# FFN prologue: place of one weight-slab split (ScalarE high part, VectorE low part) relative to the second step's gate, product and hidden hand-over

A Trainium2 kernel in raw Bass, reviewed for correctness before it was run.

## The reference

~~~python
import jax, jax.numpy as jnp
from jax import lax
import numpy as np
D_MODEL = 1024
BATCH = 1
SEQ = 256
DEPTH = 2
D_FF = 2816
D_MIX = D_MODEL
POOL_CH = D_MIX // 2
POOL_WINDOWS = (2, 4, 8, 16)
POOL_GROUPS = len(POOL_WINDOWS)
POOL_GC = POOL_CH // POOL_GROUPS
CONV_CH = D_MIX - POOL_CH
CONV_WIDTH = 31
AB_IN = POOL_CH + 2 * CONV_CH
SGU_CH = D_MIX
SGU_HEADS = 8
SGU_HC = SGU_CH // SGU_HEADS
CHUNK = 128
N_EVEN = (DEPTH + 1) // 2
N_ODD = DEPTH // 2
EPS = 1e-6
kernel_name = "hybrid_pool_conv_sgu_macaron"
def rms_norm(x, g):
    xf = x.astype(jnp.float32)
    y = xf * lax.rsqrt(jnp.mean(xf * xf, axis=-1, keepdims=True) + EPS)
    return (y * g.astype(jnp.float32)).astype(x.dtype)
def layer_norm(x, g, b):
    xf = x.astype(jnp.float32)
    mu = jnp.mean(xf, axis=-1, keepdims=True)
    var = jnp.mean(jnp.square(xf - mu), axis=-1, keepdims=True)
    y = (xf - mu) * lax.rsqrt(var + EPS)
    return (y * g.astype(jnp.float32) + b.astype(jnp.float32)).astype(x.dtype)
def swiglu_ffn(x, w_in, w_out):
    gate, up = jnp.split(x @ w_in, 2, axis=-1)
    return (jax.nn.silu(gate) * up) @ w_out
def pool_mixer(u, w, b, scale):
    bsz, t_len, _ = u.shape
    csum = jnp.cumsum(u.astype(jnp.float32), axis=1)
    pos = jnp.arange(t_len, dtype=jnp.int32)
    means = []
    for g, win in enumerate(POOL_WINDOWS):
        cg = csum[..., g * POOL_GC:(g + 1) * POOL_GC]
        shifted = jnp.pad(cg[:, :t_len - win], ((0, 0), (win, 0), (0, 0)))
        count = jnp.minimum(pos + 1, win).astype(jnp.float32)[None, :, None]
        means.append((cg - shifted) / count)
    pooled = jnp.concatenate(means, axis=-1).astype(u.dtype) - u
    pooled = pooled.reshape(bsz, t_len, POOL_GROUPS, POOL_GC)
    mixed = jnp.einsum('btgc,gcd->btgd', pooled, w) + b
    return mixed.reshape(bsz, t_len, POOL_CH) * scale
def conv_module(h, conv_w, conv_b, ln_g, ln_b):
    a, gate = jnp.split(h, 2, axis=-1)
    g = a * jax.nn.sigmoid(gate)
    y = lax.conv_general_dilated(
        g, conv_w[:, None, :], window_strides=(1,), padding=((CONV_WIDTH - 1, 0),),
        dimension_numbers=('NWC', 'WIO', 'NWC'), feature_group_count=CONV_CH) + conv_b
    return jax.nn.silu(layer_norm(y, ln_g, ln_b))
def pool_conv_mixer(xn, w_in, pool_w, pool_b, pool_scale, conv_w, conv_b, ln_g, ln_b, w_out):
    h = xn @ w_in
    ya = pool_mixer(h[..., :POOL_CH], pool_w, pool_b, pool_scale)
    yb = conv_module(h[..., POOL_CH:], conv_w, conv_b, ln_g, ln_b)
    return jnp.concatenate([ya, yb], axis=-1) @ w_out
def sgu_mixer(xn, w_in, ln_g, ln_b, w_s, b_s, w_out):
    bsz, t_len, _ = xn.shape
    z = jax.nn.gelu(xn @ w_in, approximate=False)
    u, v = jnp.split(z, 2, axis=-1)
    v = layer_norm(v, ln_g, ln_b)
    v = v.reshape(bsz, t_len // CHUNK, CHUNK, SGU_HEADS, SGU_HC)
    mask = jnp.tril(jnp.ones((CHUNK, CHUNK), dtype=w_s.dtype))
    w_masked = w_s * mask
    v = jnp.einsum('hst,bnthc->bnshc', w_masked, v) + b_s.T[None, None, :, :, None]
    v = v.reshape(bsz, t_len, SGU_CH)
    return (u * v) @ w_out
def setup_inputs(seed: int = 0) -> dict:
    key = jax.random.key(seed)
    ks = iter(jax.random.split(key, 32))
    def nrm(shape, scale):
        return jax.random.normal(next(ks), shape, jnp.float32) * scale
    def gain(shape):
        return 1.0 + nrm(shape, 0.05)
    return {
        "x": nrm((BATCH, SEQ, D_MODEL), 1.0),
        "ffn1_norm": gain((DEPTH, D_MODEL)),
        "ffn1_w_in": nrm((DEPTH, D_MODEL, 2 * D_FF), D_MODEL ** -0.5),
        "ffn1_w_out": nrm((DEPTH, D_FF, D_MODEL), D_FF ** -0.5),
        "mix_norm": gain((DEPTH, D_MODEL)),
        "ffn2_norm": gain((DEPTH, D_MODEL)),
        "ffn2_w_in": nrm((DEPTH, D_MODEL, 2 * D_FF), D_MODEL ** -0.5),
        "ffn2_w_out": nrm((DEPTH, D_FF, D_MODEL), D_FF ** -0.5),
        "ab_w_in": nrm((N_EVEN, D_MODEL, AB_IN), D_MODEL ** -0.5),
        "pool_w": nrm((N_EVEN, POOL_GROUPS, POOL_GC, POOL_GC), POOL_GC ** -0.5),
        "pool_b": nrm((N_EVEN, POOL_GROUPS, POOL_GC), 0.02),
        "pool_scale": 0.5 + nrm((N_EVEN, POOL_CH), 0.05),
        "conv_w": nrm((N_EVEN, CONV_WIDTH, CONV_CH), CONV_WIDTH ** -0.5),
        "conv_b": nrm((N_EVEN, CONV_CH), 0.02),
        "conv_ln_g": gain((N_EVEN, CONV_CH)),
        "conv_ln_b": nrm((N_EVEN, CONV_CH), 0.02),
        "ab_w_out": nrm((N_EVEN, D_MIX, D_MODEL), D_MIX ** -0.5),
        "sgu_w_in": nrm((N_ODD, D_MODEL, 2 * SGU_CH), D_MODEL ** -0.5),
        "sgu_ln_g": gain((N_ODD, SGU_CH)),
        "sgu_ln_b": nrm((N_ODD, SGU_CH), 0.02),
        "sgu_w": nrm((N_ODD, SGU_HEADS, CHUNK, CHUNK), CHUNK ** -0.5),
        "sgu_b": 1.0 + nrm((N_ODD, SGU_HEADS, CHUNK), 0.05),
        "sgu_w_out": nrm((N_ODD, SGU_CH, D_MODEL), SGU_CH ** -0.5),
        "final_norm": gain((D_MODEL,)),
    }
def reference(x, ffn1_norm, ffn1_w_in, ffn1_w_out, mix_norm, ffn2_norm, ffn2_w_in, ffn2_w_out,
              ab_w_in, pool_w, pool_b, pool_scale, conv_w, conv_b, conv_ln_g, conv_ln_b, ab_w_out,
              sgu_w_in, sgu_ln_g, sgu_ln_b, sgu_w, sgu_b, sgu_w_out, final_norm):
    for i in range(DEPTH):
        x = x + 0.5 * swiglu_ffn(rms_norm(x, ffn1_norm[i]), ffn1_w_in[i], ffn1_w_out[i])
        xn = rms_norm(x, mix_norm[i])
        if i % 2 == 0:
            j = i // 2
            y = pool_conv_mixer(xn, ab_w_in[j], pool_w[j], pool_b[j], pool_scale[j],
                                conv_w[j], conv_b[j], conv_ln_g[j], conv_ln_b[j], ab_w_out[j])
        else:
            j = i // 2
            y = sgu_mixer(xn, sgu_w_in[j], sgu_ln_g[j], sgu_ln_b[j], sgu_w[j], sgu_b[j], sgu_w_out[j])
        x = x + y
        x = x + 0.5 * swiglu_ffn(rms_norm(x, ffn2_norm[i]), ffn2_w_in[i], ffn2_w_out[i])
    return rms_norm(x, final_norm)
_drawn_inputs = setup_inputs
def setup_inputs(seed=0):
    import zlib
    import numpy as np
    out = dict(_drawn_inputs(seed))
    spreads = {}
    factors = {'pool_b': 7.805,
     'conv_b': 3.172,
     'conv_ln_b': 6.462,
     'sgu_ln_g': 3.727,
     'sgu_ln_b': 8.0,
     'sgu_b': 3.485}
    for name, (base, spread) in spreads.items():
        noise = np.random.default_rng([zlib.crc32(name.encode()), seed]).standard_normal(out[name].shape)
        drawn = base * np.exp(spread * noise) if base else spread * noise
        out[name] = __import__('jax').numpy.asarray(drawn.astype(out[name].dtype))
    for name, factor in factors.items():
        out[name] = (out[name] * factor).astype(out[name].dtype)
    return out
~~~

## The kernel before

This version passed the check below.

Parts that the change does not touch are left out, as marked.

~~~python
from contextlib import ExitStack
import concourse.bass as bass
from concourse import mybir
ALU = mybir.AluOpType
ACT = mybir.ActivationFunctionType
F32 = mybir.dt.float32
F32R = mybir.dt.float32r
I32 = mybir.dt.int32
P = 128
EPS = 1e-6
POOL_WINDOWS = (2, 4, 8, 16)
WARM_UP = 4
SLAB = 2048
WIDTH = 256
WIDE = 512
RAW = 3
RING = 6
def at(count, per, i):
    return count if i is None else i * per + count
def hybrid_trunk(nc, x, ffn1_norm, ffn1_w_in, ffn1_w_out, mix_norm, ffn2_norm, ffn2_w_in, ffn2_w_out,
                 ab_w_in, pool_w, pool_b, pool_scale, conv_w, conv_b, conv_ln_g, conv_ln_b, ab_w_out,
                 sgu_w_in, sgu_ln_g, sgu_ln_b, sgu_w, sgu_b, sgu_w_out, final_norm, out):
    _, T, D = x.shape
    TT = T // P
    KD = D // P
    FF = ffn1_w_out.shape[1]
    STEPS = FF // WIDTH
    POOL_CH = pool_scale.shape[1]
    CONV_CH = conv_b.shape[1]
    TAPS = conv_w.shape[1]
    CT = CONV_CH // P
    G = len(POOL_WINDOWS)
    HEADS = sgu_w.shape[1]
    HALF = D // 2
# ... lines 35 to 53 left out
    TOTAL = base[-1]
# ... lines 55 to 66 left out
    with ExitStack() as ctx:
        def sb(name, shape, dt=F32):
            return ctx.enter_context(nc.sbuf_tensor(name, shape, dt))
        def sem(name):
            return ctx.enter_context(nc.semaphore(name))
# ... lines 72 to 99 left out
        ROOTS = 2 * (len(stages) + 1) + 2
        CONSTS = 11
        ga = ctx.enter_context(nc.psum_tensor("ga", [P, 2, T], F32))
        ub = ctx.enter_context(nc.psum_tensor("ub", [P, 2, T], F32))
        row = [b[:, :, :].rearrange("p a b -> p (a b)") for b in (ga, ub)]
        acc = [[ctx.enter_context(nc.psum_tensor(f"acc{t}{h}", [P, HALF], F32)) for h in range(2)]
               for t in range(TT)]
        tp = [ctx.enter_context(nc.psum_tensor(f"tp{b}", [P, 512], F32)) for b in range(2)]
        LEAD = TAPS - 1
# ... lines 109 to 127 left out
        EARLY, PE_TAPS, SEEDS = 10, 21, 8
        PAIRS = (TAPS - SEEDS - 1) // 2
# ... lines 130 to 142 left out
        DIAGS = 2 * KD
# ... lines 144 to 146 left out
        TURNS = STEPS - 1
        Q = 32
# ... lines 149 to 436 left out
        def _(act):
# ... lines 438 to 442 left out
                act.wait_ge(raw_landed[n % RAW], at(32 * (n // RAW + 1), 32 * RING // RAW, i))
                if n >= RING:
                    act.wait_ge(slab_used, at(n - RING + 1, RING, i))
                act.activation(w_hi[:, n % RING, :], raw[:, n % RAW, :], ACT.Copy).then_inc(hi_split, 1)
            def split_to(n):
                nonlocal nxt
                while nxt <= min(n, TOTAL - 1):
                    split(nxt)
                    nxt += 1
            def norm(k, t, ahead=0):
                for h in range(2):
                    act.wait_ge(x_ready, 4 * (k - 1) + 2 * t + h + 1)
                    act.activation(xs[:, t, h * HALF:(h + 1) * HALF], xres[:, t, h * HALF:(h + 1) * HALF],
                                   ACT.Square, scale=float(D) ** -0.5,
                                   accum_out=ms[:, t, h:h + 1]).then_inc(ms_ready, 1)
                split_to(ahead)
                for h in range(2):
                    n = small[("norm", k, t, h)]
                    act.wait_ge(small_full, n + 1)
                    act.activation(xn_hi[:, 4 * h:4 * h + 4, t * P:(t + 1) * P],
                                   tp[n % 2][:, :].rearrange("p (c t) -> p c t", c=4), ACT.Copy)\
                        .then_inc(xn_hi_ready, 1)
            def piece(n, lo, hi, landed):
                act.wait_ge(landed, 32)
                act.activation(w_hi[:, n, lo:hi], raw[:, n, lo:hi], ACT.Copy)\
                    .then_inc(hi_split if hi == SLAB else hi_piece, 1)
            def square(t, h):
                act.wait_ge(x_landed[t][h], 16)
                c = slice(h * HALF, (h + 1) * HALF)
                act.activation(xs[:, t, c], xres[:, t, c], ACT.Square, scale=float(D) ** -0.5,
                               accum_out=ms[:, t, h:h + 1]).then_inc(ms_ready, 1)
            def chunk_hi(c, t, bank, a):
                return act.activation(xn_hi[:, c, t * P:(t + 1) * P], bank[:, a * P:(a + 1) * P], ACT.Copy,
                                      scale=gain_cols[:, c:c + 1])
            def pair_hi(t, p):
                act.wait_ge(pair_full, 2 * t + p + 1)
                chunk_hi(2 * p, t, acc[t][p], 0)
                chunk_hi(2 * p + 1, t, acc[t][p], 1).then_inc(first_hi, 1)
            def second_hi(t):
                n = small[("norm", 0, t, 1)]
                act.wait_ge(small_full, n + 1)
                for a in range(3):
                    chunk_hi(4 + a, t, tp[n % 2], a)
                chunk_hi(7, t, tp[n % 2], 3).then_inc(first_hi, 1)
            def opening():
                nonlocal nxt
                square(0, 0)
                act.wait_ge(gain_cols_ready, 1)
                pair_hi(0, 0)
                piece(0, 0, 512, early_landed[0])
                pair_hi(0, 1)
                piece(0, 512, 1024, early_landed[0])
                piece(0, 1024, 1536, raw_landed[0])
                piece(0, 1536, 2048, raw_landed[0])
                square(1, 0)
                pair_hi(1, 0)
                pair_hi(1, 1)
                second_hi(0)
                piece(1, 0, 1024, early_landed[1])
                piece(1, 1024, 2048, raw_landed[1])
                second_hi(1)
                square(0, 1)
                piece(2, 0, 1024, raw_landed[2])
                gate_rows(0, 0, 0, 0, ACT.Silu, scaled=True)
                piece(2, 1024, 2048, raw_landed[2])
                square(1, 1)
                split(3)
                gate_rows(1, 0, 0, 0, ACT.Silu, scaled=True)
                nxt = 4
            def final(t):
                last = len(stages)
                for h in range(2):
                    act.wait_ge(x_ready, 4 * (last - 1) + 2 * t + h + 1)
                    c, o = slice(h * HALF, (h + 1) * HALF), (2 * t + h) * HALF
                    act.activation(scratch[:, o:o + HALF], xres[:, t, c], ACT.Square, scale=float(D) ** -0.5,
                                   accum_out=ms[:, t, h:h + 1]).then_inc(ms_ready, 1)
                act.wait_ge(gained, 2 * t + 2)
                act.wait_ge(rstd_ready, ROOTS - 1 + t)
                act.activation(xs[:, t, HALF:], xs[:, t, HALF:], ACT.Copy, scale=rstd[:, t:t + 1])\
                    .then_inc(scaled[1], 1)
            def gate(n, f, func, i=None, per=2):
                act.wait_ge(slab_used, at(n + 1, RING, i))
                if f:
                    act.wait_ge(ub_free, at(f, per, i))
                act.activation(sgh[:, 0, :, :], ga[:, :, :], func).then_inc(ga_free, 1)
            def gate_rows(t, n, r, f, func, i=None, per=2, scaled=False):
                if t == 0:
                    act.wait_ge(first_rows, at(r + 1, per, i))
                else:
                    act.wait_ge(slab_used, at(n + 2, RING, i))
                if f:
                    act.wait_ge((ga_free, ub_free)[t], at(f, per, i))
                if scaled:
                    if n == 0:
                        act.wait_ge(rstd_ready, t + 1)
                    act.activation(sgh[:, 0, t, :], row[t][:, 0:WIDTH], func, scale=rstd[:, t:t + 1])\
                        .then_inc(gated, 1)
                else:
                    act.activation(sgh[:, 0, t, :], row[t][:, 0:WIDTH], func).then_inc(gated, 1)
            def hidden_hi(slot, n, d, i=None):
                act.wait_ge(slab_used, at(n, RING, i))
                act.wait_ge(turn_landed, at(64 * d, 128, i))
                act.activation(by_quarters(act_hi, slot), turn, ACT.Copy).then_inc(h_hi_done, 1)
            def last_hi(count):
                act.wait_ge(hidden_full, count)
                act.activation(act_hi[:, 4:6, :], tp[0][:, :].rearrange("p (j t) -> p j t", j=2),
                               ACT.Copy).then_inc(h_hi_done, 1)
            for k, (kind, *_) in enumerate(stages):
                b, f = base[k], fill0[k]
                if k == 0:
                    opening()
                else:
                    norm(k, 0, b + {"ffn": 2, "mix0": 1, "mix1": 3}[stages[k - 1][0]])
                    split_to(b)
                    norm(k, 1)
                    split_to(b + (1 if kind == "ffn" else 3))
                r, e = unit0[k], ffn0[k]
                if kind == "ffn":
                    late = k == 0
                    if k:
                        gate_rows(0, b, r, f, ACT.Silu)
                        split_to(b + 3)
                        gate_rows(1, b, r, f, ACT.Silu)
                    d = e // STEPS * TURNS
                    split_to(b + 5)
                    split_to(b + 6)
                    for t in range(TT):
                        gate_rows(t, b + 2, r + 1, f + 1, ACT.Silu, scaled=late)
                    hidden_hi(0, b + 2, d + 1)
                    split_to(b + 7)
                    with act.Fori(0, (STEPS - 3) // 2) as i:
                        for j in range(2):
                            n, s = b + 4 + 3 * j, 2 + j
                            hidden_hi(1 - j, n, d + s, i)
                            split(n + 4, i)
                            for t in range(TT):
                                gate_rows(t, n, r + s, f + s, ACT.Silu, i, scaled=late)
                            split(n + 5, i)
                            split(n + 6, i)
                    nxt += 3 * (STEPS - 3)
                    n, s = b + 4 + 3 * (STEPS - 3), STEPS - 1
                    hidden_hi(1, n, d + s)
                    split_to(n + 4)
                    for t in range(TT):
                        gate_rows(t, n, r + s, f + s, ACT.Silu, scaled=late)
                    last_hi(e // STEPS + 1)
                    split_to(n + 6)
                elif kind == "mix0":
                    gate_rows(0, b, r, f, ACT.Sigmoid)
                    gate_rows(1, b, r, f, ACT.Sigmoid)
                    split_to(b + 4)
                    n = small[("hidden", k)]
                    act.wait_ge(small_full, n + 1)
                    act.wait_ge(consts, CONSTS)
                    act.activation(conv_in[:, 0:2, LEAD:], tp[n % 2][:, :].rearrange("p (j t) -> p j t", j=2),
                                   ACT.Copy).then_inc(small_free, 1)
                    split_to(b + 5)
                    def build_taps(lo, hi):
                        for m in range(lo, hi):
                            if m >= DIAGS:
                                act.wait_ge(tap_used, m - DIAGS + 1)
                            c, q = pe_taps[m]
                            act.activation(tap_diag(m), ident[:, :], ACT.Copy, scale=taps[:, c, q:q + 1])\
                                .then_inc(tap_built, 1)
                    def multiply(lo, hi):
                        for m in range(lo, hi):
                            n, a = (m - 1) // 2, (m - 1) % 2
                            if n >= len(products) and a == 0:
                                act.wait_ge(added, n - len(products) + 1)
                            to = products[n % len(products)][:, a, :] if m else pair_sums[:, 1, :]
                            q = SEEDS + m
                            act.activation(to, conv_in[:, CT - 1, q:q + T], ACT.Copy,
                                           scale=taps[:, CT - 1, q:q + 1]).then_inc(product_ready, 1)
                    def rows_out(t):
                        if t == 0:
                            act.wait_ge(first_rows, r + 2)
                        else:
                            act.wait_ge(slab_used, b + 6)
                        act.activation(u[:, t, :], row[t], ACT.Copy).then_inc((ga_free, ub_free)[t], 1)
                    def pooled_out(j):
                        n = small[("pooled", j)]
                        act.wait_ge(small_full, n + 1)
                        act.activation(pooled[:, 2 * j:2 * j + 2, :],
                                       tp[n % 2][:, :].rearrange("p (g t) -> p g t", g=2), ACT.Copy)\
                            .then_inc(small_free, 1)
                    def pool_out(j):
                        n = small[("pool", j)]
                        act.wait_ge(small_full, n + 1)
                        for a, done in ((0, mixed_ready), (1, small_free)):
                            g = 2 * j + a
                            act.activation(mixed[:, g, :], tp[n % 2][:, a * T:(a + 1) * T], ACT.Identity,
                                           bias=pool_bias[:, g:g + 1], scale=cols[:, 1, g:g + 1]).then_inc(done, 1)
                        act.wait_ge(mixed_ready, j + 1)
                        act.wait_ge(small_free, n + 1)
                        act.activation(act_hi[:, 2 * j:2 * j + 2, :], mixed[:, 2 * j:2 * j + 2, :], ACT.Copy)\
                            .then_inc(mix_hi, 1)
                    gate(b + 2, f + 1, ACT.Sigmoid)
                    split_to(b + 6)
                    act.wait_ge(cols_ready, 1)
                    build_taps(0, 8)
                    split_to(b + 7)
                    build_taps(8, DIAGS)
                    act.activation(warm[:, :], ident[:, 0:1], ACT.Silu)
                    split_to(b + 8)
                    act.wait_ge(ub_free, f + 2)
                    multiply(0, 5)
                    rows_out(0)
                    multiply(5, 9)
                    rows_out(1)
                    multiply(9, 13)
                    pooled_out(0)
                    multiply(13, 15)
                    pooled_out(1)
                    multiply(15, 19)
                    pool_out(0)
                    build_taps(DIAGS, PE_TAPS)
                    multiply(19, 21)
                    pool_out(1)
                    multiply(21, 2 * PAIRS + 1)
                    split_to(b + 9)
                    for j in range(2):
                        act.wait_ge(yc_ready, j + 1)
                        act.activation(sq[:, 2 * j:2 * j + 2, :], yc[:, 2 * j:2 * j + 2, :], ACT.Square)\
                            .then_inc(sq_ready, 1)
                    split_to(b + 10)
                    for c in range(CT):
                        if c < 2:
                            act.wait_ge(yn_ready, 1)
                        else:
                            act.wait_ge(small_free, small["spread"] + 1)
                        act.activation(sq[:, c, :], y[:, c, :], ACT.Silu, bias=cols[:, 4, c:c + 1],
                                       scale=cols[:, 3, c:c + 1]).then_inc(post_ready, 1)
                        if c % 2:
                            act.wait_ge(post_ready, c + 1)
                            act.activation(act_hi[:, 3 + c:5 + c, :], sq[:, c - 1:c + 1, :], ACT.Copy)\
                                .then_inc(mix_hi, 1)
                    split_to(b + 11)
                else:
                    for j in range(2):
                        for t in range(TT):
                            if t == 0:
                                act.wait_ge(first_rows, r + j + 1)
                            else:
                                act.wait_ge(slab_used, b + 2 * j + 2)
                            act.wait_ge(small_full, small[("norm", k, 1, 1)] + 1)
                            act.activation(xs[:, t, j * WIDE:(j + 1) * WIDE], row[t], ACT.Gelu)\
                                .then_inc((ga_free, ub_free)[t], 1)
                            split_to(b + (4, 7, 8, 9)[2 * j + t])
                    act.wait_ge(mix1_landed, 16 * 3)
                    for j in range(4):
                        bank, free = ((ga, ga_free), (ub, ub_free))[j % 2]
# ... lines 694 to 705 left out
        def _(dve):
# ... lines 707 to 773 left out
                                             op0=ALU.mult, op1=ALU.add).then_inc(x_ready, 1)
                dve.wait_ge(gain_landed[last % 2], gain_count(last))
                for h in range(2):
                    dve.wait_ge(x_ready, 4 * (last - 1) + 2 * t + h + 1)
                    c = slice(h * HALF, (h + 1) * HALF)
                    dve.tensor_tensor(xs[:, t, c], xres[:, t, c], gain[:, last % 2, c], ALU.mult)\
                        .then_inc(gained, 1)
                dve.wait_ge(ms_ready, 4 * last + 2 * t + 2)
                root_wait(dve.tensor_scalar(ms_eps[:, t:t + 1], ms[:, t, 0:1], ms[:, t, 1:2], EPS,
                                            ALU.add, ALU.add))
                dve.wait_ge(gained, 2 * t + 1)
                dve.tensor_scalar(xs[:, t, 0:HALF], xs[:, t, 0:HALF], rstd[:, t:t + 1], None, ALU.mult)\
                    .then_inc(scaled[0], 1)
            def piece(n, lo, hi, count):
                if hi == SLAB:
                    dve.wait_ge(hi_split, count)
                else:
                    dve.wait_ge(hi_piece, count)
                dve.tensor_tensor(w_lo[:, n, lo:hi], raw[:, n, lo:hi], w_hi[:, n, lo:hi].bitcast(F32),
                                  ALU.subtract).then_inc(lo_split if hi == SLAB else lo_piece, 1)
            def chunk_lo(c, t, bank, a):
                tok = slice(t * P, (t + 1) * P)
                return dve.scalar_tensor_tensor(out=xn_lo[:, c, tok], in0=bank[:, a * P:(a + 1) * P],
                                                scalar=gain_cols[:, c:c + 1], in1=xn_hi[:, c, tok].bitcast(F32),
                                                op0=ALU.mult, op1=ALU.subtract)
            def pair_lo(t, p):
                dve.wait_ge(first_hi, 2 * t + p + 1)
                chunk_lo(2 * p, t, acc[t][p], 0)
                chunk_lo(2 * p + 1, t, acc[t][p], 1).then_inc(first_lo, 1)
            def second_lo(t):
                n = small[("norm", 0, t, 1)]
                dve.wait_ge(first_hi, 5 + t)
                for a in range(3):
                    chunk_lo(4 + a, t, tp[n % 2], a)
                chunk_lo(7, t, tp[n % 2], 3).then_inc(small_free, 1)
            def mean_eps(t, squares):
                nonlocal roots
                roots += 1
                dve.wait_ge(ms_ready, squares)
                dve.tensor_scalar(ms_eps[:, t:t + 1], ms[:, t, 0:1], ms[:, t, 1:2], EPS, ALU.add, ALU.add)\
                    .then_inc(eps_ready, 1)
            def opening():
                nonlocal nxt
                dve.wait_ge(gain_turned, 1)
                dve.tensor_copy(gain_cols[:, :], row[1][:, 0:KD]).then_inc(gain_cols_ready, 1)
                dve.wait_ge(gain_cols_ready, 1)
                pair_lo(0, 0)
                piece(0, 0, 512, 1)
                pair_lo(0, 1)
                piece(0, 512, 1024, 2)
                piece(0, 1024, 1536, 3)
                piece(0, 1536, 2048, 1)
                pair_lo(1, 0)
                pair_lo(1, 1)
                second_lo(0)
                piece(1, 0, 1024, 4)
                piece(1, 1024, 2048, 2)
                second_lo(1)
                mean_eps(0, 3)
                piece(2, 0, 1024, 5)
                product_rows(0, 0, scaled=True)
                to_blocks(0, 0)
                piece(2, 1024, 2048, 3)
                mean_eps(1, 4)
                product_rows(1, 0, scaled=True)
                to_blocks(1, 0)
                nxt = 3
            def product(n, f, out):
                dve.wait_ge(slab_used, n + 1)
                dve.wait_ge(ga_free, f + 1)
                dve.tensor_tensor(out, ub[:, :, :], sgh[:, 0, :, :], ALU.mult).then_inc(ub_free, 1)
            def product_rows(t, g, turned=0, i=None, scaled=False):
                if turned and t == 0:
                    dve.wait_ge(hidden_full, turned)
                dve.wait_ge(gated, at(g + t + 1, 4, i))
                if scaled:
                    if g == 0:
                        dve.wait_ge(rstd_ready, t + 1)
                    dve.scalar_tensor_tensor(out=sgh[:, 1, t, :], in0=row[t][:, WIDTH:WIDE],
                                             scalar=rstd[:, t:t + 1], in1=sgh[:, 0, t, :], op0=ALU.mult,
                                             op1=ALU.mult).then_inc((ga_free, ub_free)[t], 1)
                else:
                    dve.tensor_tensor(sgh[:, 1, t, :], row[t][:, WIDTH:WIDE], sgh[:, 0, t, :], ALU.mult)\
                        .then_inc((ga_free, ub_free)[t], 1)
            def to_blocks(t, f, i=None):
                dve.wait_ge((ga_free, ub_free)[t], at(f + 1, 2, i))
                dve.transpose(blocks[:, :, :, t, :].rearrange("p b c j -> p c b j"),
                              sgh[:, 1, t, :].rearrange("p (c i b) -> p c b i", c=2, b=4))\
                    .then_inc(blocks_ready, 1)
            def hidden_lo(slot, e, i=None):
                dve.wait_ge(h_hi_done, at(e + 1, 2, i))
                dve.tensor_tensor(by_quarters(act_lo, slot), turn, by_quarters(act_hi, slot).bitcast(F32),
                                  ALU.subtract).then_inc(h_done, 1)
            def last_lo(e):
                dve.wait_ge(h_hi_done, e + 1)
                dve.tensor_tensor(act_lo[:, 4:6, :], tp[0][:, :].rearrange("p (j t) -> p j t", j=2),
                                  act_hi[:, 4:6, :].bitcast(F32), ALU.subtract).then_inc(h_done, 1)
            def shares():
                dve.wait_ge(consts, CONSTS)
                for g, w in enumerate(POOL_WINDOWS):
                    dve.tensor_scalar(share[:, g, :], cnt_i[:, :], float(w), None, ALU.min)\
                        .then_inc(share_done, 1)
                dve.wait_ge(share_done, G)
                dve.reciprocal(share[:, :, :], share[:, :, :]).then_inc(share_done, 1)
                dve.wait_ge(share_done, G + 1)
                dve.tensor_copy(window[:, :, 0, 0:16], share[:, :, :]).then_inc(share_done, 1)
            for k, (kind, *_) in enumerate(stages):
                b, f, e = base[k], fill0[k], ffn0[k]
                if k == 0:
                    opening()
                else:
                    norm(k, 0, b + {"ffn": 2, "mix0": 1, "mix1": 3}[stages[k - 1][0]])
                    split_to(b)
                    norm(k, 1)
                    split_to(b + (1 if kind == "ffn" else 3))
                g = gated0[k]
                if kind == "ffn":
                    late = k == 0
                    if k:
                        product_rows(0, g, e // STEPS)
                        to_blocks(0, f)
                        split_to(b + 3)
                        product_rows(1, g)
                        to_blocks(1, f)
                    split_to(b + 5)
                    split_to(b + 6)
                    for t in range(TT):
                        product_rows(t, g + 2, scaled=late)
                    hidden_lo(0, e)
                    for t in range(TT):
                        to_blocks(t, f + 1)
                    split_to(b + 7)
                    with dve.Fori(0, (STEPS - 3) // 2) as i:
                        for j in range(2):
                            n, s = b + 4 + 3 * j, 2 + j
                            hidden_lo(1 - j, e + 1 + j, i)
                            split(n + 4, i)
                            for t in range(TT):
                                product_rows(t, g + 2 * s, 0, i, late)
                                to_blocks(t, f + s, i)
                            split(n + 5, i)
                            split(n + 6, i)
                    nxt += 3 * (STEPS - 3)
                    if k == 0:
                        shares()
                        n = small["taps"]
                        dve.wait_ge(small_full, n + 1)
                        dve.tensor_copy(taps[:, :, :],
                                        tp[n % 2][:, 0:CT * TAPS].rearrange("p (c k) -> p c k", c=CT))\
                            .then_inc(small_free, 1)
                        n = small["columns"]
                        dve.wait_ge(small_full, n + 1)
                        dve.tensor_copy(cols[:, :, :], tp[n % 2][:, 0:5 * CT].rearrange("p (r c) -> p r c", c=CT))\
                            .then_inc(small_free, 1)
                        dve.wait_ge(small_free, n + 1)
                        dve.tensor_tensor(pool_bias[:, :], cols[:, 0, :], cols[:, 1, :], ALU.mult)\
                            .then_inc(cols_ready, 1)
                    n, s = b + 4 + 3 * (STEPS - 3), STEPS - 1
                    hidden_lo(1, e + s - 1)
                    split_to(n + 4)
                    for t in range(TT):
                        product_rows(t, g + 2 * s, scaled=late)
                    last_lo(e + s)
                    split_to(n + 6)
                elif kind == "mix0":
                    product_rows(0, g, e // STEPS)
                    product_rows(1, g)
                    split_to(b + 4)
                    last = {}
                    def tap(i):
                        c, q = dve_taps[i]
                        end = {0: TAPS, 1: TAPS, 2: TAPS - PE_TAPS, 3: SEEDS}[c] - 1
                        to = y[:, c, :] if q == end else tap_sum[c]
                        if q == 0:
                            ins = dve.tensor_scalar(to, conv_in[:, c, 0:T], taps[:, c, 0:1],
                                                    cols[:, 2, c:c + 1], ALU.mult, ALU.add)
                        else:
                            dve.wait_ge(conv_step, last[c])
                            ins = dve.scalar_tensor_tensor(out=to, in0=conv_in[:, c, q:q + T],
                                                           scalar=taps[:, c, q:q + 1], in1=tap_sum[c],
                                                           op0=ALU.mult, op1=ALU.add)
                        ins.then_inc(conv_step, 1)
                        last[c] = i + 1
                    dve.wait_ge(small_free, small[("hidden", k)] + 1)
                    for i in range(2 * EARLY):
                        tap(i)
                    product(b + 3, f + 1, conv_in[:, 2:4, LEAD:])
                    dve.wait_ge(ub_free, f + 2)
                    for i in range(2 * EARLY, len(dve_taps)):
                        tap(i)
                        left = len(dve_taps) - 1 - i
                        if left in (9, 4):
                            j = 0 if left == 9 else 1
                            dve.wait_ge(mix_hi, j + 1)
                            dve.tensor_tensor(act_lo[:, 2 * j:2 * j + 2, :], mixed[:, 2 * j:2 * j + 2, :],
                                              act_hi[:, 2 * j:2 * j + 2, :].bitcast(F32), ALU.subtract)\
                                .then_inc(mix_ready, 1)
                    dve.wait_ge(tap_used, PE_TAPS)
                    dve.wait_ge(conv_step, last[2])
                    dve.tensor_tensor(y[:, 2, :], ga[:, 0, :], y[:, 2, :], ALU.add).then_inc(ga_free, 1)
                    nxt = b + 9
                    dve.wait_ge(mean_full, 1)
                    mean = ub[:, 0:1, :].broadcast_to([P, 2, T])
                    for j in range(2):
                        dve.tensor_tensor(yc[:, 2 * j:2 * j + 2, :], y[:, 2 * j:2 * j + 2, :], mean, ALU.subtract)\
                            .then_inc(yc_ready, 1)
                    dve.wait_ge(yc_ready, 2)
                    dve.engine_nop().then_inc(ub_free, 1)
                    dve.wait_ge(lo_split, b + 9)
                    split_to(b + 9)
                    n = small["var"]
                    dve.wait_ge(small_full, n + 1)
                    roots += 1
                    dve.tensor_scalar(ms_eps[:, :], tp[n % 2][:, 0:TT], EPS, None, ALU.add).then_inc(eps_ready, 1)
                    dve.wait_ge(eps_ready, roots)
                    dve.engine_nop().then_inc(small_free, 1)
                    n = small["spread"]
                    dve.wait_ge(small_full, n + 1)
                    spread = tp[n % 2][:, 0:T].rearrange("p (a t) -> p a t", a=1).broadcast_to([P, 2, T])
                    for j, done in enumerate((yn_ready, small_free)):
                        dve.tensor_tensor(y[:, 2 * j:2 * j + 2, :], yc[:, 2 * j:2 * j + 2, :], spread, ALU.mult)\
                            .then_inc(done, 1)
                    for j in range(2):
                        dve.wait_ge(mix_hi, j + 3)
                        dve.tensor_tensor(act_lo[:, 4 + 2 * j:6 + 2 * j, :], sq[:, 2 * j:2 * j + 2, :],
                                          act_hi[:, 4 + 2 * j:6 + 2 * j, :].bitcast(F32), ALU.subtract)\
                            .then_inc(mix_ready, 1)
                    split_to(b + 11)
                else:
                    for j in range(2):
                        for t in range(TT):
                            dve.wait_ge((ga_free, ub_free)[t], f + j + 1)
                            s = own(dve.bn_stats(stats[:, t, j, :], xs[:, t, j * WIDE:(j + 1) * WIDE]))
                            split_to(b + (4, 7, 8, 8)[2 * j + t])
                    dve.wait_ge(dve_step, s)
                    for t in range(TT):
                        s = own(dve.bn_aggr(mv[:, t, :], stats[:, t, :, :].rearrange("p a b -> p (a b)")))
                    dve.wait_ge(dve_step, s)
                    root_wait(dve.tensor_scalar(ms_eps[:, :], mv[:, :, 1], EPS, None, ALU.add))
                    dve.wait_ge(mix1_landed, 16 * 3)
                    for t in range(TT):
                        s = own(dve.scalar_tensor_tensor(out=xs[:, t, :], in0=xs[:, t, :], scalar=mv[:, t, 0:1],
                                                         in1=ln_g, op0=ALU.subtract, op1=ALU.mult))
                    for t in range(TT):
                        dve.wait_ge(dve_step, s - 1 + t)
                        dve.scalar_tensor_tensor(out=xs[:, t, :], in0=xs[:, t, :], scalar=rstd[:, t:t + 1],
                                                 in1=ln_b, op0=ALU.mult, op1=ALU.add).then_inc(v_ready, 1)
                    for j in range(2):
                        n = small[("spatial_w", j)]
                        dve.wait_ge(small_full, n + 1)
                        dve.tensor_copy(spatial_wT[:, 4 * j:4 * j + 4, :],
# ... lines 1025 to 1372 left out
_INS = ['x', 'ffn1_norm', 'ffn1_w_in', 'ffn1_w_out', 'mix_norm', 'ffn2_norm', 'ffn2_w_in', 'ffn2_w_out',
        'ab_w_in', 'pool_w', 'pool_b', 'pool_scale', 'conv_w', 'conv_b', 'conv_ln_g', 'conv_ln_b', 'ab_w_out',
        'sgu_w_in', 'sgu_ln_g', 'sgu_ln_b', 'sgu_w', 'sgu_b', 'sgu_w_out', 'final_norm']
_OUTS = [((1, 256, 1024), 'float32')]
def kernel(**inputs):
# ... lines 1378 to 1383 left out
    for name in _INS:
        a = _np.ascontiguousarray(inputs[name])
        arrays[f"in_{name}_dram"] = a
        args.append(nc.dram_tensor(f"in_{name}_dram", a.shape, _mybir.dt.from_np(a.dtype), kind="ExternalInput").ap())
    for i, (shape, dtype) in enumerate(_OUTS):
        dt = _mybir.dt.from_np(_np.dtype(dtype))
        args.append(nc.dram_tensor(f"out_{i}_dram", shape, dt, kind="ExternalOutput").ap())
# ... lines 1391 to 1395 left out
~~~

## The change

The FFN streams fp32 weight slabs and splits each into a high part on ScalarE and a low residue on VectorE before TensorE uses it. The change stops splitting slab `b + 6` ahead of step 1's gate and product rows. The following `split_to(b + 7)` now handles it, after the first hidden block has been taken over. Slab `b + 6` is not needed until step 2's input slabs have been consumed, so the gate and product on the critical path can start sooner.

~~~diff
--- before.py
+++ after.py
@@ -564,9 +564,8 @@
                         split_to(b + 3)
                         gate_rows(1, b, r, f, ACT.Silu)
                     d = e // STEPS * TURNS
                     split_to(b + 5)
-                    split_to(b + 6)
                     for t in range(TT):
                         gate_rows(t, b + 2, r + 1, f + 1, ACT.Silu, scaled=late)
                     hidden_hi(0, b + 2, d + 1)
                     split_to(b + 7)
@@ -895,9 +894,8 @@
                         split_to(b + 3)
                         product_rows(1, g)
                         to_blocks(1, f)
                     split_to(b + 5)
-                    split_to(b + 6)
                     for t in range(TT):
                         product_rows(t, g + 2, scaled=late)
                     hidden_lo(0, e)
                     for t in range(TT):
~~~

## The check

The check is the build for the chip, then a run in the instruction-level simulator with its race detector on. The run must end, and the outputs must be finite and agree with the reference within bounds. The ways it can end:

A. it passes
B. a data race: two accesses to the same memory (SBUF, PSUM or DRAM) that nothing orders, a PSUM bank conflict among them
C. a semaphore race: a wait that different increments can meet, or an increment or clear that is not ordered with a wait and can change what the wait sees
D. deadlock or hang: instructions wait on each other for ever, whether the build finds the cycle, the simulator stops, or the run times out
E. NaN or inf turns up in an output or on the way
F. wrong values: finite, but they differ from the reference by more than the check allows
G. a read of memory that was never written or still holds another tile's data, or an access out of bounds
H. the build refuses the kernel: no space, an operand or instruction that the hardware rules do not allow, or a check of the builder such as low-precision accumulation
I. the chip stops the program with an error

## The review, before the run

**What moves.** `split_to(n)` loops `while nxt <= min(n, TOTAL - 1)`, so dropping one call skips no slab. The next call, `split_to(b + 7)`, now does b+6 and b+7. Both engines lose the same line, so the high and low orders still agree.

**Counter at loop entry.** `nxt` is b+8 before and after the change. The loop splits `n + 4` to `n + 6` with n = b+4+3j+6i, which is b+8 to b+31 over 4 trips of 2. `nxt += 3 * (STEPS - 3)` adds 24, giving b+32, and the next call is `split_to(n + 4)` = b+32. No gap and no repeat. In stage 0, ScalarE enters with nxt = 4 and VectorE with 3; both reach 6 after `split_to(b + 5)`.

**When TensorE needs slab b+6.** The counts imply the slab order: step 0 input b, b+1; step 1 input b+2, b+3; step 2 input b+4, b+5; step 0 output weights b+6. The step 1 gates wait for `first_rows` and for `slab_used` ≥ b+4. Neither needs b+6, and slabs up to b+5 are still split beforehand.

**Ring waits.** `split(b+6)` waits for `slab_used` ≥ b+1 and `split(b+7)` for b+2. The second gate has already waited for b+4, so the moved split adds no new ring wait. Slot (b+6) % 6 is the slot of slab b, which has been used by then.

**`raw_landed`.** For n = 6 the wait is 96 on slot 0, unchanged. A later split only postpones the reload of that raw slot, presumably held on `lo_split`. The wait value and the landing semaphore stay the same.

**Possible cycle.** `hidden_hi(0, b + 2, d + 1)` waits for `turn_landed`, and split b+6 now sits behind it. The block-turn DMA needs `blocks_ready` from step 0's `to_blocks`, which VectorE still issues before `split_to(b + 5)`. VectorE's `hidden_lo(0, e)` waits for `h_hi_done`, then does the step 1 `to_blocks`, then splits b+6.

A cycle therefore needs the DMA issuer to place the load of slab b+9 (which reuses b+6's raw slot, RAW = 3) ahead of step 0's turn in one queue. That load would wait for split b+6, which waits for the turn. In the steady loop, the turn of step s is consumed after split n+6 and before the next step's `split(n + 4)`. Carrying that back to step 0 puts its turn before load b+8 or so. Step 0's blocks are ready before split b+4, so the natural place is near load b+7. Step 1's turn behind load b+9 would be harmless, since split b+6 does not need it. The issuer's code is not shown, so this is the place that deserves the least trust.

**Races.**
- `sgh[:, 0, t]` is rewritten only after `ga_free`/`ub_free` ≥ f+1, signalled by the product that read it.
- `blocks` is rewritten after `hidden_lo(0)`, hence after `turn_landed`.
- `act_hi` slot 0 is still covered by `slab_used` ≥ b+2, and `act_lo` follows through `h_hi_done`.
- `sgh[:, 1, t]` is read by `to_blocks` and rewritten by step 1's product on the same in-order engine. In stage 0 the old split of slab 6 gave an indirect semaphore path for t = 1. In later FFN stages split b+3 precedes that `to_blocks`, so the old version appears to have relied on engine order there as well, and it passed.
- PSUM rows: `gated` orders ScalarE before VectorE, and the fills wait on the free counts. None of this moved.

**Numerics, shapes, build.** The same instructions run on the same operands; no tile, dtype or bound changes.

Chances: A 75%, B 4%, C 1%, D 16%, E 0.5%, F 1.5%, G 1%, H 0.5%, I 0.5%.

Forecast: A

## The result

The version failed with a data race.

~~~text
RaceCondition: Single-core race (core 0)
WRITE(sgh) without proper synchronization with prior op READ(sgh) which is DVE instruction #256, but this WRITE is only synchronized with DVE instructions through #255.
Prior Instruction I-2275 : DVE StreamTranspose wait:S[ub_free]>=16 out=[dt.float32@xs_set+32:[[2048, 128], [64, 2], [128, 4], [1, 32]]] in=[dt.float32@sgh_set+768:[[1024, 128], [128, 2], [1, 4], [4, 32]]]  update:S[blocks_ready]++1
Current Instruction I-2283 : DVE TensorTensor wait:S[gated]>=28 out=[dt.float32@sgh_set+768:[[1024, 128], [1, 256]]] in=[dt.float32@ub_set+256:[[512, 128], [1, 256]], dt.float32@sgh_set+256:[[1024, 128], [1, 256]]] op=AluOpType.mult  update:S[ub_free]++1
~~~

## The repair

A later version passed the same check. Against the failing version:

~~~diff
--- before.py
+++ after.py
@@ -889,18 +889,19 @@
                 if kind == "ffn":
                     late = k == 0
                     if k:
                         product_rows(0, g, e // STEPS)
                         to_blocks(0, f)
                         split_to(b + 3)
                         product_rows(1, g)
                         to_blocks(1, f)
                     split_to(b + 5)
+                    dve.wait_ge(blocks_ready, TT * (e // STEPS * TURNS + 1))
                     for t in range(TT):
                         product_rows(t, g + 2, scaled=late)
                     hidden_lo(0, e)
                     for t in range(TT):
                         to_blocks(t, f + 1)
                     split_to(b + 7)
                     with dve.Fori(0, (STEPS - 3) // 2) as i:
                         for j in range(2):
                             n, s = b + 4 + 3 * j, 2 + j
~~~

## Why

**The two accesses.** The message names a StreamTranspose that reads `sgh` from element 768, waiting for `ub_free` ≥ 16, and a TensorTensor that writes the same 256 elements, waiting for `gated` ≥ 28. Element 768 is `sgh[:, 1, 1, :]`, so these are `to_blocks` and `product_rows` for t = 1.

**Which stage.**
- `STEPS` is 2816 / 256 = 11. Stage 0 raises `gated` 22 times and mix0's two `gate_rows` raise it twice, so g = 24 in stage 2. Step 1 waits for `at(g + t + 1, 4, i)` with g + 2, which is 28 for t = 1.
- `ub_free` gets 11 from stage 0 and 4 from mix0 (`product_rows(1)`, `product`, `rows_out(1)`, the `engine_nop`). So f = 15, and `to_blocks(1, f)` waits for 16.

The race is therefore in the second FFN, between step 0's transpose and step 1's product.

**What orders them.** VectorE runs `to_blocks(0, f)`, `split_to(b + 3)`, `product_rows(1, g)`, `to_blocks(1, f)`, `split_to(b + 5)`, then step 1's products.

Step 1 uses slabs b+2 and b+3, whose splits follow `to_blocks(0, f)`. A TensorE wait on their `lo_split` therefore covers the t = 0 transpose. The refill of `ub` presumably waits for `product_rows(1, g)` through `ub_free`, and from there `gated` leads back to VectorE. Code order puts that product directly before the transpose, which fits "through #255".

The transpose itself raises only `blocks_ready`. The two splits after it, b+4 and b+5, belong to step 2, so nothing step 1 waits for depends on them. The link through the turn is `hidden_lo(0, e)`, and it stands after the products. In the loop `hidden_lo` stands before them.

Stage 0 differs. `opening()` leaves VectorE at `nxt = 3`, so slab 3, which step 1 needs, is split after `to_blocks(1, 0)`.

**What the deleted lines did.** The version before passed, so the split of b+6, placed ahead of the gates and products, carried the missing order. The likely route is a load of b+6 queued behind a wait on `blocks_ready`, then `raw_landed`, `hi_split` and the product. Reuse of the raw slot does not explain it: that slot held b+3, whose split precedes the transpose. The DMA issuer and TensorE code are left out, so the exact route is not settled, nor which of the two deleted lines would have sufficed.

**The repair.** It is one line: `dve.wait_ge(blocks_ready, TT * (e // STEPS * TURNS + 1))`. Each FFN makes 2 + 2 + 4 · 2 · 2 = 20 transposes, which is `TT * TURNS`. In stage 2, e = 11 and the wait is 22: stage 0's 20 plus this stage's two. All 22 precede the wait in VectorE's own stream, so it cannot block on later work, and no later transpose can meet it early.

This is a cure: the writer waits for the reader's own completion. In stage 0 the same line waits for 2 and appears redundant. The repair leaves the b+6 splits deleted.

## On a chip

Harm on a chip looks unlikely but is not run: two splits and the t = 0 product stand between the transpose and the write in VectorE's stream, and the Trainium skill's page "TensorE: Matmul & The Clock Gate" calls that engine's queue strict FIFO. The skill's measurements of stale data between VectorE instructions with no wait concern a read after a write, so nothing shown measures a write after a read such as this one.

## The review in hindsight

The review reached the exact pair and dismissed it: "In later FFN stages split b+3 precedes that `to_blocks`, so the old version appears to have relied on engine order there as well, and it passed." That assumed the passing version had no semaphore path there. But that version also had `split_to(b + 6)` between the transpose and the product on VectorE, and ahead of step 1's gates on ScalarE, and those are the lines being deleted. Its pass was evidence that the lines might carry the order.

The sentence before it, "In stage 0 the old split of slab 6 gave an indirect semaphore path for t = 1", spoke of that path for stage 0 alone, where it appears not to be needed. Stage 0 has another path, because `nxt = 3` leaves slab 3 to be split after `to_blocks(1, 0)`. The later stages lack it.

The printed code was enough to raise the alarm. `to_blocks` raises only `blocks_ready`; in the loop `hidden_lo` precedes `product_rows`, in the prologue it follows. The file also waits on VectorE's own increments elsewhere, as in `dve.wait_ge(share_done, G)`, a sign that program order alone was not taken as enough. The review's main effort went to a DMA queue cycle, and B got 4%.

## What to carry to other kernels

When an instruction is moved or dropped, list the waits it carried as well as its data, because an unrelated buffer may have been ordered only through them. Do not take a pass of the older version as proof that engine order satisfies the race detector; the deleted line may have been the link. For a scratch buffer reused every step, check the prologue apart from the loop and find the semaphore that the last reader raises. Then check that the next write waits, directly or through a chain that the change leaves in place, for the count that the completion of this read, or of a later compute instruction on the reader's engine, brings, or, on one engine, that an explicit drain stands between.
